# A change to a kernel

A Trainium2 kernel in Tile. Each change is traced through the code before it is run; then its result is given, and at the end why.

## The inputs

From the reference program:

~~~python
D_MODEL = 1024
BATCH = 1
SEQ = 512
DEPTH = 4
N_MIXERS = 4
N_A = (DEPTH + 3) // 4
N_B = (DEPTH + 2) // 4
N_C = (DEPTH + 1) // 4
N_D = DEPTH // 4
HEAD_DIM = 64
NORM_EPS = 1e-5
FFN_HIDDEN = ((8 * D_MODEL + 3 * 256 - 1) // (3 * 256)) * 256
RW_HEADS = D_MODEL // HEAD_DIM
RW_N = HEAD_DIM
RW_DECAY_LORA = 64
RW_AAA_LORA = 64
RW_GATE_LORA = 128
RW_GN_EPS = 64e-5
SW_Q_HEADS = 16
SW_KV_HEADS = 2
SW_GROUP = SW_Q_HEADS // SW_KV_HEADS
SW_WINDOW = 128
SW_BLOCK = 128
ROPE_THETA = 10000.0
SG_CHUNK = 128
SG_WIDTH = 2 * D_MODEL
SG_GROUPS = 16
SG_GROUP_DIM = SG_WIDTH // SG_GROUPS
GLA_HEADS = 4
GLA_DK = D_MODEL // 2
GLA_DV = D_MODEL
GLA_HK = GLA_DK // GLA_HEADS
GLA_HV = GLA_DV // GLA_HEADS
GLA_GATE_LORA = 16
GLA_TAU = 16.0
GLA_CHUNK = 64
kernel_name = 'hybrid_interleaved_rwkv7_swa_sgu_gla'
~~~

The reference program's inputs, by name, type and shape:

~~~text
x: float32 [1, 512, 1024]
positions: int32 [1, 512]
norm_mix: float32 [4, 1024]
norm_ffn: float32 [4, 1024]
ffn_w_in: float32 [4, 1024, 5632]
ffn_w_out: float32 [4, 2816, 1024]
norm_final: float32 [1024]
rw_mu: float32 [1, 6, 1024]
rw_w_rkv: float32 [1, 3, 1024, 1024]
rw_w0: float32 [1, 1024]
rw_w1: float32 [1, 1024, 64]
rw_w2: float32 [1, 64, 1024]
rw_a0: float32 [1, 1024]
rw_a1: float32 [1, 1024, 64]
rw_a2: float32 [1, 64, 1024]
rw_g1: float32 [1, 1024, 128]
rw_g2: float32 [1, 128, 1024]
rw_k_k: float32 [1, 1024]
rw_k_a: float32 [1, 1024]
rw_r_k: float32 [1, 16, 64]
rw_gn_g: float32 [1, 1024]
rw_gn_b: float32 [1, 1024]
rw_w_o: float32 [1, 1024, 1024]
sw_w_qkv: float32 [1, 1024, 1280]
sw_b_qkv: float32 [1, 1280]
sw_sinks: float32 [1, 16]
sw_w_o: float32 [1, 1024, 1024]
sw_b_o: float32 [1, 1024]
sg_w_in: float32 [1, 1024, 4096]
sg_b_in: float32 [1, 4096]
sg_ln_g: float32 [1, 2048]
sg_ln_b: float32 [1, 2048]
sg_w_s: float32 [1, 16, 128, 128]
sg_b_s: float32 [1, 16, 128]
sg_w_o: float32 [1, 2048, 1024]
sg_b_o: float32 [1, 1024]
gla_w_in: float32 [1, 1024, 3088]
gla_w_a2: float32 [1, 16, 512]
gla_b_a: float32 [1, 512]
gla_gn_g: float32 [1, 1024]
gla_w_o: float32 [1, 1024, 1024]
~~~

## The kernel

This version passes the check below. Parts that the changes do not touch are left out, as marked.

~~~python
import bisect
import math
import re
from contextlib import ExitStack
import concourse.bass as bass
import concourse.tile as tile
from concourse import mybir
F32 = mybir.dt.float32
F32R = mybir.dt.float32r
I32 = mybir.dt.int32
AF = mybir.ActivationFunctionType
ALU = mybir.AluOpType
AX = mybir.AxisListType
PSUM = bass.MemoryType.PSUM
P = 128
S = 512
D = 1024
KT = D // P
HID = 2816
# ... lines 20 to 24 left out
WIDTHS = (512, 512, 512, 512, 384, 384)
# ... lines 26 to 32 left out
class View:
    def __init__(self, buf, dims, p0, lo, steps):
        self.buf, self.dims, self.p0, self.lo, self.steps = buf, dims, p0, lo, steps
# ... lines 36 to 42 left out
        return math.prod(n for n, _ in self.dims[1:])
# ... lines 44 to 51 left out
        dims, p0, lo = [], self.p0, self.lo
# ... lines 53 to 62 left out
    def rearrange(self, pattern, **sizes):
        left, right = [[g.strip("()").split() for g in re.findall(r"\([^)]*\)|\S+", x)] for x in pattern.split("->")]
        at = {}
        for g, (n, s) in zip(left, self.dims):
            known = math.prod(sizes.get(w, 1) for w in g)
            for w in reversed(g):
                m = sizes[w] if w in sizes else n // known
                at[w] = (m, s)
                s *= m
        dims = []
        for g in right:
            n, s = at[g[-1]]
            for w in reversed(g[:-1]):
                assert at[w][0] == 1 or at[w][1] == n * s, pattern
                n *= at[w][0]
            dims.append((n, s))
        return self.derive(dims, lambda t: t.rearrange(pattern, **sizes))
    def unsqueeze(self, axis):
        return self.derive(self.dims[:axis] + [(1, 0)] + self.dims[axis:], lambda t: t.unsqueeze(axis))
    def to_broadcast(self, shape):
        return self.derive([(n, s if n == m else 0) for (m, s), n in zip(self.dims, shape)], lambda t: t.to_broadcast(shape))
# ... lines 84 to 130 left out
    def tile(self, shape, dtype, name):
        b = Buf(self, shape, dtype, name)
        self.bufs_made.append(b)
        dims, s = [], 1
        for n in reversed(shape[1:]):
            dims.insert(0, (n, s))
            s *= n
        return View(b, [(shape[0], 0)] + dims, 0, 0, ())
# ... lines 139 to 145 left out
class Program:
# ... lines 147 to 150 left out
        self.tc, self.ops, self.last = tc, [], None
        nc = tc.nc
        self.tensor, self.vector, self.scalar = Engine(self, "PE", nc.tensor), Engine(self, "DVE", nc.vector), Engine(self, "ACT", nc.scalar)
# ... lines 154 to 158 left out
    def add(self, eng, call, cost, lat):
# ... lines 160 to 170 left out
        self.last = op
        return op
    def record(self, eng, what, args, kw):
# ... lines 174 to 190 left out
        for v, w in [(v, False) for v in reads] + [(v, True) for v in writes]:
# ... lines 192 to 196 left out
            p0, p1, lo, hi = v.box()
# ... lines 198 to 212 left out
        columns = sum(v.free() == 1 and v is not views[0] and n > 1 for v in views)
# ... lines 214 to 373 left out
        for _ in range(n):
# ... lines 375 to 391 left out
    def count(self, work, span, t, cost, columns):
# ... lines 393 to 396 left out
        part = min(1.0, ((n + 1) * span - t) / cost)
# ... lines 398 to 407 left out
class K:
    def __init__(self, prog, d, es):
# ... lines 410 to 412 left out
        self.sm = self.pool("sm", 2)
        self.ps = self.pool("ps", 8, space=PSUM)
        nc, c = self.nc, self.const
        self.ident = c.tile([P, P], F32, name="ident")
# ... lines 417 to 435 left out
    def weight_pools(self, raw, part, es=None, **kw):
# ... lines 437 to 459 left out
        for n, (r, _) in vec_rows().items():
# ... lines 461 to 468 left out
    def pair(self):
        return self.slot(F32R), self.slot(F32R)
    def bank(self):
        return self.ps.tile([P, S], F32, name="ps")
    def weights(self, view, nk, n, pool=False):
        nc = self.nc
        raw = self.wr.tile([P, 1024], F32, name="wraw")
        hi = self.wh.tile([P, 1024], F32R, name="whi")
        lo = self.wl.tile([P, 1024], F32R, name="wlo")
# ... lines 478 to 487 left out
    def mm3(self, out, ah, al, bh, bl, start, stop):
        mm = self.nc.tensor.matmul
        mm(out, ah, bh, start=start, stop=False, skip_group_check=True)
        mm(out, ah, bl, start=False, stop=False, skip_group_check=True)
        mm(out, al, bh, start=False, stop=stop, skip_group_check=True)
    def gemm(self, w, x, evac, ncol=P):
        ps = self.bank()
        hi, lo = self.weights(w, KT, ncol)
# ... lines 496 to 506 left out
        runs = [ks[i:i + 2] for i in range(0, len(ks), 2)]
# ... lines 508 to 525 left out
    def finish(self, half, nh):
# ... lines 527 to 529 left out
        for b in bs:
            sq = self.slot()
# ... lines 532 to 560 left out
    def parts(self, ts):
        out = []
        for t in ts:
            n = t.shape[-1]
            hi, lo = self.pair()
# ... lines 566 to 587 left out
        for _ in range(3):
# ... lines 589 to 591 left out
    def rcol(self, b0=0, b1=NB):
        nc = self.nc
        ms, col = [self.sm.tile([P, NB], F32, name=n)[:, :b1 - b0] for n in ("ms", "rcol")]
# ... lines 595 to 599 left out
    def token_squares(self):
        nc = self.nc
        ss, ms = self.sm.tile([P, 2 * NB], F32, name="ss2"), self.sm.tile([P, NB], F32, name="ms")
        st, mv = self.lay.tile([P, 2, 6], F32, name="xst"), self.lay.tile([P, 2], F32, name="xmv")
# ... lines 604 to 619 left out
    def rstd(self, ms=None):
        nc = self.nc
        if ms is None:
            col = self.rcol()
        else:
            col = self.sm.tile([P, NB], F32, name="rcol")
# ... lines 626 to 629 left out
        bc = self.slot()
# ... lines 631 to 633 left out
        nc.scalar.copy(bc, ps)
        return ps, bc
# ... lines 636 to 651 left out
    def ffn(self, i, g_next):
        nc, d = self.nc, self.d
        col = self.rcol()
        neg = self.sm.tile([P, NB], F32, name="ncol")
        nc.vector.tensor_scalar(neg, col, -1.0, None, op0=ALU.mult)
# ... lines 657 to 659 left out
        for n, part in enumerate(PARTS):
            gs = {}
            for kh, j in enumerate(part):
                w = d['ffn_w_a'][i, j] if j < 4 else d['ffn_w_b'][i, j - 4]
                blocks.append((n, kh, gs, self.hidden(w, WIDTHS[j], x, col, neg, gs, kh)))
        for m, (n, kh, gs, steps) in enumerate(blocks):
            for _ in steps:
                pass
            if kh:
                if m + 1 < len(blocks):
                    for _ in range(2):
# ... lines 671 to 674 left out
        at = {v: k for k, v in self.LEFT.items()}
        return self.parts(q[at[key]] if key in at else self.combine(q, key))
    def out_fast(self, *a):
        for _ in self.out_steps(*a):
            pass
    def out_steps(self, w, nsub, x, last):
# ... lines 681 to 683 left out
        for name, ps in self.seven(w, S, x, nsub):
            for half, nh, sign in where[name]:
# ... lines 686 to 688 left out
                if last and name in ('m2', 'm6', 'm7', 'm4'):
                    self.finish(half, nh)
            yield
    def seven(self, w, W, x, nsub=4, rows=False):
        nc = self.nc
        m = 1024 // W
        us = [(k, min(m, nsub - k)) for k in range(0, nsub, m)] if rows else [(k, min(2, nsub - k)) for k in range(0, nsub, 2)]
        def load(q):
            t = []
            for k, n in us:
                raw = self.wr.tile([P, 1024], F32, name="wraw")[:, :n * W]
                nc.sync.dma_start(raw, w[q][:, k * W:(k + n) * W])
                t.append(raw)
            return t
        def add(a, q):
            for (k, n), t in zip(us, a):
                nc.gpsimd.dma_start(t, w[q][:, k * W:(k + n) * W], accum_op=ALU.add)
        def mm(key, ps, raw, first, last):
            xs = x(key)
            for u, (k0, n) in enumerate(us):
                hi = self.wh.tile([P, 1024], F32R, name="whi")[:, :n * W]
                lo = self.wl.tile([P, 1024], F32R, name="wlo")[:, :n * W]
                self.split(raw[u], hi, lo)
                if rows:
                    for j in range(W // P):
                        for k in range(n):
                            xh, xl = xs[(k0 + k) // 2]
                            t = slice((k0 + k) % 2 * 256, (k0 + k) % 2 * 256 + 256)
                            c = slice(k * W + j * P, k * W + (j + 1) * P)
                            self.mm3(ps[:, j * 256:(j + 1) * 256], hi[:, c], lo[:, c], xh[:, t], xl[:, t],
                                     first and k0 + k + j == 0, last and k0 + k == nsub - 1)
                    continue
                for b in range(2):
                    for k in range(n):
                        if callable(xs):
                            (xh, xl), t = xs(k0 + k), slice(b * P, (b + 1) * P)
                        else:
                            (xh, xl), t = xs[u], slice(k * 256 + b * P, k * 256 + (b + 1) * P)
                        c = slice(k * W, (k + 1) * W)
                        self.mm3(ps[b], xh[:, t], xl[:, t], hi[:, c], lo[:, c], first and k0 + k == 0, last and k0 + k == nsub - 1)
        banks = lambda: self.bank() if rows else [self.bank()[:, :W] for _ in range(2)]
        a = load(0)
        p = banks()
        mm('x11', p, a, True, True)
# ... lines 733 to 735 left out
        mm('x12', s, e, True, True)
        yield 'm2', s
        b = load(2)
        add(b, 0)
        r = banks()
        mm('s5', r, b, True, True)
        yield 'm5', r
        c = load(3)
        add(b, 3)
        t = banks()
        mm('s3', t, c, True, True)
        yield 'm3', t
        add(c, 2)
        mm('s6', p, b, False, True)
        yield 'm6', p
        mm('s7', p, c, False, True)
        yield 'm7', p
        add(b, 1)
        mm('x22', p, b, False, True)
        yield 'm4', p
    def hidden(self, w, W, x, col, neg, gs, kh):
        nc = self.nc
        got, gate = {}, {}
        def copy(ps):
            e = [self.slot()[:, :W] for _ in range(2)]
            for b in range(2):
                nc.scalar.copy(e[b], ps[b])
            return e
        def give(up, half):
# ... lines 765 to 767 left out
            for j0 in range(0, W // P, 2):
                ps = self.bank()
                n = min(2, W // P - j0)
                for j in range(n):
                    for b in range(2):
                        nc.tensor.transpose(ps[:, (j * 2 + b) * P:(j * 2 + b + 1) * P], up[b][:, (j0 + j) * P:(j0 + j + 1) * P], self.ident)
                t = self.more()[:, :n * 256]
                nc.scalar.copy(t, ps[:, :n * 256])
                gs.setdefault((kh, half), []).append(t)
        for name, ps in self.seven(w, W, x):
            if name in ('m1', 'm5'):
                got[name] = copy(ps)
            elif name == 'm2':
                gate[0] = got['m1']
                for b in range(2):
                    nc.vector.tensor_add(gate[0][b], ps[b], gate[0][b])
                    nc.scalar.activation(gate[0][b], gate[0][b], AF.Silu, scale=col[:, b:b + 1])
            elif name == 'm3':
                got[name] = [self.slot()[:, :W] for _ in range(2)]
# ... lines 787 to 795 left out
            else:
                gate[1] = [self.slot()[:, :W] for _ in range(2)]
                for b in range(2):
                    nc.scalar.activation(gate[1][b], ps[b], AF.Silu, scale=col[:, b + 2:b + 3])
                give(got['m5'], 1)
            yield
    def out_proj(self, w, x, last=True):
        for nh in range(2):
            c = slice(nh * S, nh * S + S)
            def ev(b, ps):
                self.nc.vector.tensor_add(self.h[b][:, c], ps, self.h[b][:, c])
                if last and b % 2:
                    self.finish(b // 2, nh)
            self.gemm_tok(w, nh * S, x, ev, last and nh == 1 and len(x) >= 4)
    def rope_tables(self):
# ... lines 811 to 820 left out
        for nm, off in (("cos", 0.25), ("sin", 0.0)):
            n = self.slot()
            nc.vector.tensor_scalar(n, ang, 0.15915494309189535, off, op0=ALU.mult, op1=ALU.add)
            nc.vector.tensor_scalar(n, n, magic, None, op0=ALU.add)
            nc.vector.tensor_scalar(n, n, magic, off, op0=ALU.subtract, op1=ALU.subtract)
            r = self.slot()
            nc.vector.scalar_tensor_tensor(r, n, -6.28125, ang, op0=ALU.mult, op1=ALU.add)
            nc.vector.scalar_tensor_tensor(r, n, -0.0019350051879882812, r, op0=ALU.mult, op1=ALU.add)
            nc.vector.scalar_tensor_tensor(r, n, -3.0199159819567e-07, r, op0=ALU.mult, op1=ALU.add)
            nc.vector.tensor_scalar(r, r, 3.1415925, -3.1415925, op0=ALU.min, op1=ALU.max)
            nc.scalar.activation(r, r, AF.Sin)
            res.append(r)
# ... lines 833 to 836 left out
    def rwkv(self, g, g_next, slots):
        nc, d = self.nc, self.d
        ex, inner, early, wide, tall = [ExitStack() for _ in range(5)]
        keepers = self.pool("rk", 16, ex)
        self.rw = self.pool("rw", 1, inner)
        one = lambda name, dt=F32, w=S: self.rw.tile([P, w], dt, name=name)
        vt = [[one(f"v{b}{c}") for c in range(2)] for b in range(NB)]
        twa, tg = one("twa"), one("tg")
        lp = self.pool("lp", 2, inner)
        keep, sel, rs = one("keep"), one("sel", w=30), one("kkrs", w=NB * 16)
# ... lines 847 to 854 left out
        nc.vector.memset(sel, 0.0)
        nc.vector.memset(sel[:64, 14:15], 1.0)
        nc.vector.memset(sel[64:, 15:16], 1.0)
        near, rbc = self.rstd(ms)
        xx = []
        def mixed(c, k):
            t = tp.tile([P, S], F32, name="t")
            x = xp.tile([P, S], F32R, name="slot"), xp.tile([P, S], F32R, name="slot")
            nc.vector.scalar_tensor_tensor(t, xx[k], v['rw_mu'](c * KT + k), hn[k], op0=ALU.mult, op1=ALU.add)
            self.split(t, *x)
            return x
        def lora(c, w, m, out, f):
            hi, lo = self.weights(w, KT, m)
            ps = self.bank()
            for k in range(KT):
                self.mm3(ps[:m], hi[:, k, :], lo[:, k, :], *mixed(c, k), k == 0, k == KT - 1)
            nc.scalar.activation(out, ps[:m], f)
        rf, kf = [[keepers.tile([P, S], F32, name="rk") for _ in range(KT)] for _ in range(2)]
        ps = [self.bank() for _ in range(KT)]
        for k in range(KT):
# ... lines 875 to 878 left out
            nc.vector.tensor_scalar(b[:, 0:1], hn[k][:, 0:1], -1.0, None, op0=ALU.mult)
            xx.append(b)
            hi, lo = self.weights(d['rw_w_k'][k * P:(k + 1) * P, :], 1, D)
            x = mixed(2, k)
            for n in range(KT):
                c = slice(n * P, (n + 1) * P)
                self.mm3(ps[n], hi[:, 0, c], lo[:, 0, c], *x, k == 0, k == KT - 1)
        for n in range(KT):
            nc.scalar.copy(kf[n], ps[n])
        heads = self.bank()
        for n in range(KT):
            sq = tp.tile([P, S], F32, name="t")
            nc.scalar.activation(sq, kf[n], AF.Square, scale=v['rw_k_k'](n))
            nc.tensor.matmul(heads[:16], sel[:, 14 - 2 * n:30 - 2 * n], sq, start=n == 0, stop=n == KT - 1)
        x = [mixed(0, k) for k in range(KT)]
        for n in range(KT):
            self.gemm(d['rw_w_r'][n], x, lambda ps: nc.scalar.copy(rf[n], ps))
            if n == 1:
                hs = tp.tile([P, S], F32, name="t")
                nc.scalar.copy(hs[:16], heads[:16])
                ps = self.bank()
                for b in range(NB):
                    nc.tensor.transpose(ps[:, b * 16:(b + 1) * 16], hs[:16, b * P:(b + 1) * P], self.ident[:16, :16])
                hc = self.sm.tile([P, NB * 16], F32, name="kkss")
                nc.vector.tensor_scalar(hc, ps[:, :NB * 16], 1e-24, None, op0=ALU.max)
                self.rsqrt(rs, hc)
            if n == 0:
                lora(1, d['rw_w1'], 64, twa[:64], AF.Tanh)
            if n == 2:
                lora(4, d['rw_a1'], 64, twa[64:], AF.Identity)
            if n == 4:
                lora(5, d['rw_g1'], P, tg, AF.Sigmoid)
        x = [mixed(3, k) for k in range(KT)]
        tall.close()
        cp = self.pool("cp", 1, early)
        mk = cp.tile([P, 7 * 64 + 1], F32, name="mk")
        nc.sync.dma_start(mk, d['rw_masks'])
        m = lambda j: mk[:, j * 64:(j + 1) * 64]
        self.mk = dict(prod=mk[:, :2 * P], low=(m(4), m(5)), b16=m(6), odd=mk[:, 7 * 64:])
# ... lines 918 to 926 stand in the diff
        def ahead(n):
            cs = slice(n * 256, n * 256 + 256)
            wa, g2 = lp.tile([P, 256], F32, name="wa"), lp.tile([P, 256], F32, name="g2")
            nc.sync.dma_start(wa[:64], d['rw_w2'][0][:, cs])
            nc.sync.dma_start(wa[64:], d['rw_a2'][0][:, cs])
            nc.sync.dma_start(g2, d['rw_g2'][0][:, cs])
            half = slice((n % 2) * 256, (n % 2) * 256 + 256)
            sb = dict(n=n, pairs=(2 * n, 2 * n + 1), cs=cs, wa=wa, g2=g2, v=[vt[b][n // 2][:, half] for b in range(NB)])
            subs.append(sb)
            self.rwkv_prepare(sb, rf, kf, twa, keep, sel, rs, ka1)
            for hf in range(2):
                self.rwkv_products(sb, hf)
            self.rwkv_inverse(sb)
            self.rwkv_direct(sb)
        ahead(0)
        for c in range(2):
            self.gemm_tok(d['rw_w_v'], c * S, x, lambda b, ps: nc.scalar.copy(vt[b][c], ps))
        wide.close()
        self.pl.update({m: self.pool(m, c, late, side="right") for m, c in LATE})
        oo = []
        for n in range(4):
            if n < 3 and ORDER:
                ahead(n + 1)
            sb = subs[n]
            sb['oo'] = [(keepers.tile([P, S], F32R, name="rk"), keepers.tile([P, S], F32R, name="rk")) for _ in range(2)]
            oo += sb['oo']
            self.rwkv_chain(sb, tg)
            if n < 3 and not ORDER:
                ahead(n + 1)
        self.load_h()
        self.rwkv_out_proj(oo, 0, 6)
        late.close()
        early.close()
        inner.close()
        self.stream(slots)
        self.begin(g_next)
        self.out_proj(d['rw_w_o'][6 * P:, :], oo[6:])
        ex.close()
    def rwkv_out_proj(self, oo, k0, k1):
        nc = self.nc
        W = 256
        for n in range(D // W):
            c = slice(n * W, (n + 1) * W)
            ps = [self.bank() for _ in range(2)]
            for k in range(k0, k1, 2):
                raw, hi, lo = self.part("et"), self.part("et", F32R), self.part("et", F32R)
                nc.sync.dma_start(raw.rearrange("p (k n) -> p k n", k=2), self.d['rw_w_o'][k * P:(k + 2) * P, c].rearrange("(k p) n -> p k n", p=P))
                nc.scalar.copy(hi, raw)
                nc.vector.tensor_sub(lo, raw, hi)
                for b in range(NB):
                    o, t = ps[b // 2][:, (b % 2) * W:(b % 2 + 1) * W], slice(b * P, (b + 1) * P)
                    for j in range(2):
                        r = slice(j * W, (j + 1) * W)
                        xh, xl = oo[k + j]
                        self.mm3(o, xh[:, t], xl[:, t], hi[:, r], lo[:, r], k + j == k0 and b % 2 == 0, k + j == k1 - 1)
            for b in range(NB):
                nc.vector.tensor_add(self.h[b][:, c], ps[b // 2][:, (b % 2) * W:(b % 2 + 1) * W], self.h[b][:, c])
    def part(self, name, dt=F32, w=S):
        p = self.pl[name]
        return p.tile([P, w], dt, name="slot" if p is self.big else name)
    def rwkv_prepare(self, sb, rf, kf, twa, keep, sel, rs, ka1):
        nc, v = self.nc, self.v
        C, G = 64, 2
        NC = S // C
        DEC = math.exp(-0.5)
        col = lambda j: slice(j * P, (j + 1) * P)
        sb['pend'] = pend = self.sm.tile([P, G, NC], F32, name="pend")
        sb['bonus'] = bonus = self.sm.tile([P, NB, G, 2], F32, name="bonus")
        sb['qk'], sb['kb'], sb['kn'] = [], [], []
        rs3 = rs.rearrange("p (b j) -> p b j", b=NB)
        ew = []
        for i, p in enumerate(sb['pairs']):
            sw, a = self.part("ew"), self.part("ew")
            ew.append((sw, a))
            for t, q, nm in ((sw, slice(0, 64), 'rw_w0'), (a, slice(64, P), 'rw_a0')):
                ps = self.bank()
                nc.tensor.matmul(ps, sb['wa'][q, col(i)], twa[q], start=True, stop=True)
                nc.scalar.activation(t, ps, AF.Sigmoid, bias=v[nm](p))
        for i, p in enumerate(sb['pairs']):
            sw, a = ew[i]
            qk, kb = [self.hp.tile([P, 2 * S], F32, name="h") if sb['n'] % 2 == 0 else self.part("qk", w=2 * S) for _ in range(2)]
            sb['qk'].append(qk)
            sb['kb'].append(kb)
# ... lines 1010 to 1012 left out
            e, ei, kk, wide, kn = [self.part("et") for _ in range(5)]
            nc.vector.tensor_tensor_scan(sw, keep, sw, 0.0, op0=ALU.mult, op1=ALU.add)
            nc.scalar.activation(e, sw, AF.Exp, scale=-DEC)
            nc.scalar.activation(ei, sw, AF.Exp, scale=DEC)
            nc.scalar.copy(wide.rearrange("p (b h d) -> p b h d", b=NB, h=2), rs3[:, :, 2 * p:2 * p + 2].unsqueeze(3).to_broadcast([P, NB, 2, 64]))
            nc.vector.tensor_copy(pend[:, i, :], self.blocks(e, NC)[:, :, C - 1])
            ps = self.bank()
            for b in range(NB):
                nc.tensor.transpose(ps[:, col(b)], wide[:, col(b)], self.ident)
            nc.vector.scalar_tensor_tensor(kk, kf[p], v['rw_k_k'](p), ps, op0=ALU.mult, op1=ALU.mult)
            nc.vector.tensor_mul(inner(qk)[:, :, :, 1:], nat(kk)[:, :, :, 1:], nat(e)[:, :, :, :C - 1])
            nc.vector.tensor_copy(inner(qk)[:, :, :, 0], nat(kk)[:, :, :, 0])
            nc.scalar.activation(kn, a, AF.Identity, scale=v['rw_k_a'](p), bias=ka1[:, p:p + 1])
# ... lines 1026 to 1030 left out
            nc.vector.tensor_mul(outer(qk), nat(rf[p]), nat(e))
            sb['kn'].append(kn)
        ps = self.bank()
        for i in range(G):
            nc.tensor.matmul(ps[:4], sel[:, 14 - 2 * i:18 - 2 * i], sb['kn'][i], start=i == 0, stop=i == G - 1)
        row = self.part("et")
        nc.scalar.copy(row[:4], ps[:4])
        ps = self.bank()
        for b in range(NB):
            nc.tensor.transpose(ps[:, b * 4:b * 4 + 4], row[:4, col(b)], self.ident[:4, :4])
        nc.vector.tensor_copy(bonus.rearrange("p b g h -> p (b g h)"), ps[:, :16])
    def rwkv_products(self, sb, hf):
        nc, mk = self.nc, self.mk
        two = lambda t: t.rearrange("p (b c) -> p b c", b=2)
        if hf == 0:
            sb['pr'] = self.part("pr" if sb['n'] % 2 else "pa", w=8 * S)
        for i in range(2):
            ps = [self.bank(), self.bank()]
            for c in range(4):
                t = slice((hf * 4 + c) * P, (hf * 4 + c + 1) * P)
                for h in range(2):
                    q = slice(h * 64, (h + 1) * 64)
                    nc.tensor.matmul(ps[h][:, c * P:(c + 1) * P], sb['kb'][i][q, t], sb['qk'][i][q, t], start=c == 0, stop=True, skip_group_check=True)
            for h in range(2):
                j = hf * 4 + i * 2 + h
                nc.vector.tensor_mul(two(sb['pr'][:, j * S:(j + 1) * S]), two(ps[h]), mk['prod'].unsqueeze(1).to_broadcast([P, 2, 2 * P]))
    def rwkv_inverse(self, sb):
        nc, mk = self.nc, self.mk
        col = lambda j: slice(j * P, (j + 1) * P)
        zx = self.part("et")
# ... lines 1061 to 1064 left out
        for k in range(4):
            r, o = slice(k * 32, k * 32 + 32), k % 2 * 32 + (P if k < 2 else 64)
            nc.vector.scalar_tensor_tensor(zx4[r, :, 0, :], z3[r, o + 16:o + 32, :], mk['odd'][r], z3[r, o:o + 16, :],
                                           op0=ALU.mult, op1=ALU.add)
        n, tt, tmp = self.part("et"), self.part("et"), self.part("et")
# ... lines 1070 to 1072 left out
        for i in range(1, 16):
            w = tmp[:, :2 * i * i].rearrange("p (b j m) -> p b j m", b=2, j=i)
            nc.vector.tensor_mul(w, n4[:, i, :, :i].unsqueeze(2).to_broadcast([P, 2, i, i]), t4[:, :, :i, :i])
            nc.vector.tensor_reduce(t4[:, :, :i, i], w, axis=AX.X, op=ALU.add)
        tx = self.part("et")
        nc.vector.transpose(tx, tt)
        tu = tx.rearrange("p (j u) -> p u j", j=16)
        b16 = mk['b16'].rearrange("p (b j) -> p b j", b=4).unsqueeze(1).to_broadcast([P, 8, 4, 16])
        eight = lambda t: t.rearrange("p (u c) -> p u c", u=8)
        halves = [(slice(0, 64), j) for j in range(8)], [(slice(64, P), j) for j in range(8)]
        blocks = [x for pair in zip(*halves) for x in pair]
        part = lambda t, r, j: t[r, j * 64:(j + 1) * 64]
        sb['inv'] = []
        for k in range(2):
            zk = lambda r, j: z[r, k * 2048 + j * 256 + (64 if r.start else P):][:, :64]
            t0, u = self.part("mt"), self.part("mt")
            src = tu[:, k * 8:k * 8 + 8, :].unsqueeze(2).to_broadcast([P, 8, 4, 16])
            nc.vector.tensor_mul(t0.rearrange("p (u b j) -> p u b j", u=8, b=4), src, b16)
            for lv in range(2):
                ps = self.bank()
                for r, j in blocks:
                    nc.tensor.matmul(part(ps, r, j), part(t0 if lv == 0 else u, r, j), self.ident[r, r], start=True, stop=True)
                if lv == 0:
                    nc.scalar.copy(u, ps)
                else:
                    t0 = self.part("mt")
                    nc.scalar.copy(t0, ps)
                ps = self.bank()
                for r, j in blocks:
                    nc.tensor.matmul(part(ps, r, j), zk(r, j), part(t0, r, j), start=True, stop=True)
                q = self.part("mt")
                nc.vector.tensor_mul(eight(q), eight(ps), mk['low'][lv].unsqueeze(1).to_broadcast([P, 8, 64]))
                ps = self.bank()
                for r, j in blocks:
                    nc.tensor.matmul(part(ps, r, j), part(q, r, j), part(u, r, j), start=True, stop=True)
                u2 = self.part("iv" if lv else "mt")
                nc.vector.tensor_add(u2, u, ps)
                u = u2
            sb['inv'].append(u)
    def rwkv_direct(self, sb):
        nc = self.nc
        for i in range(2):
            ps = [self.bank() for _ in range(2)]
            for bb in range(2):
                kt, tp = self.part("mt"), self.bank()
                for j in range(4):
                    t = (bb * 4 + j) * P
                    nc.tensor.transpose(tp[:, j * P:(j + 1) * P], sb['qk'][i][:, t:t + P], self.ident)
                nc.scalar.copy(kt, tp)
                for b in range(2):
                    for h in range(2):
                        for c, ru in ((0, slice(64, P)), (1, slice(0, 64))):
                            o, j = (b * 2 + c) * P + h * 64, i * 4 + h * 2 + b
                            nc.tensor.matmul(ps[c][h * 64:(h + 1) * 64, (bb * 2 + b) * 64:(bb * 2 + b + 1) * 64], kt[ru, o:o + 64],
                                             sb['inv'][bb][ru, j * 64:(j + 1) * 64], start=True, stop=True)
            inner = sb['qk'][i].rearrange("p (b x c) -> p b x c", b=NB, x=4)
            for c in range(2):
                nc.scalar.copy(inner[:, :, 1 + c, :], ps[c][:, :NB * 64].rearrange("p (b c) -> p b c", b=NB))
    def rwkv_chain(self, sb, tg):
        nc, mk = self.nc, self.mk
        C, G, W = 64, 2, 256
        col = lambda j: slice(j * P, (j + 1) * P)
        hc = lambda i, h: slice(i * P + h * 64, i * P + (h + 1) * 64)
        mm = lambda *a, **k: nc.tensor.matmul(*a, skip_group_check=True, **k)
# ... lines 1137 to 1224 stand in the diff
    def row(self, ap, n=S):
        t = self.slot()
        self.nc.sync.dma_start(t[:, :n], ap.partition_broadcast(P).rearrange("p o n -> p (o n)"))
        return t[:, :n]
    def blocks(self, t, n=NB):
        return t.rearrange("p (b c) -> p b c", b=n)
    def swa(self, g_next):
        nc, d, v = self.nc, self.d, self.v
        w = d['sw_w_qkv']
        x = self.operand()
        cos, sin = self.rope_tables()
        sink = self.lay.tile([P, 16], F32, name="sink")
        nc.sync.dma_start(sink, d['sw_sinks'].partition_broadcast(P).rearrange("p o s -> p (o s)"))
        mask = self.lay.tile([P, 2, P], F32, name="mask")
        nc.gpsimd.memset(mask, 0.0)
        nc.gpsimd.affine_select(mask[:, 0, :], mask[:, 0, :], [[1, P]], ALU.is_gt, -1e30, base=0, channel_multiplier=-1)
        nc.gpsimd.affine_select(mask[:, 1, :], mask[:, 1, :], [[-1, P]], ALU.is_ge, -1e30, base=0, channel_multiplier=1)
        _, rbc = self.rstd()
        self.add_row(d['sw_b_o'])
        self.begin(g_next)
        def project(n, dst):
            def ev(ps):
                nc.vector.tensor_mul(dst, ps, rbc)
                nc.scalar.activation(dst, dst, AF.Identity, bias=v['sw_b_qkv'](n))
            self.gemm(w[n], x, ev)
        def rope(src, dst):
            t, rot = self.slot(), self.slot()
            for j in range(4):
                nc.sync.dma_start(rot[j * 32:j * 32 + 32], src[(j ^ 1) * 32:(j ^ 1) * 32 + 32])
            nc.gpsimd.tensor_mul(t, src, cos)
            nc.vector.tensor_mul(dst, rot, sin)
            nc.vector.tensor_add(dst, dst, t)
        kr, kk = self.slot(), self.slot()
        project(8, kr)
        rope(kr, kk)
        kd = [self.slot(), self.slot()]
        for j in range(2):
            for o in range(2):
                nc.scalar.copy(kd[j][o * 64:(o + 1) * 64, :], kk[j * 64:(j + 1) * 64, :])
        vr, vt = self.slot(), self.slot()
        project(9, vr)
        ps = self.bank()
        for b in range(NB):
            nc.tensor.transpose(ps[:, b * P:(b + 1) * P], vr[:, b * P:(b + 1) * P], self.ident)
        nc.vector.tensor_copy(vt, ps)
        oo = [self.pair() for _ in range(KT)]
        for kv in range(2):
            q = []
            for n in range(4):
                qr = self.slot()
                q.append(self.slot())
# ... lines 1276 to 1280 left out
    def attend(self, kv, b, q, kd, vt, sink, mask, oo):
        nc = self.nc
        lo = 0 if b else 1
        t = slice(b * P, (b + 1) * P)
        sc = [self.slot() for _ in range(4)]
        s4 = [s.rearrange("p (i k c) -> p i k c", i=2, k=2) for s in sc]
        sv = lambda h: s4[(h % 2) * 2 + h // 4][:, (h // 2) % 2, lo:, :]
        mx, nm, sm, se = [self.sm.tile([P, 8], F32, name=n) for n in ("mx", "nm", "smx", "se")]
        pick = lambda m, par, j: m[:, 4 * j + par:4 * j + par + 3:2]
        for j in range(2):
            ps = [self.bank().rearrange("p (i k c) -> p i k c", i=2, k=2) for _ in range(2)]
            for i in range(2):
                for par in range(2):
                    hs = slice(par * 64, (par + 1) * 64)
                    nc.tensor.matmul(ps[par][:, i, lo:, :], q[j * 2 + i][hs, t], kd[hs, (b - 1 + lo) * P:(b + 1) * P], start=True, stop=True)
            for par in range(2):
                sj = s4[par * 2 + j][:, :, lo:, :]
                nc.vector.scalar_tensor_tensor(sj, ps[par][:, :, lo:, :], 0.125, mask[:, lo:, :].unsqueeze(1).to_broadcast([P, 2, 2 - lo, P]),
                                               op0=ALU.mult, op1=ALU.add)
                nc.vector.tensor_reduce(pick(mx, par, j), sj, axis=AX.XY, op=ALU.max)
# ... lines 1301 to 1304 left out
        for h in range(8):
            nc.scalar.activation(sv(h), sv(h), AF.Exp, bias=nm[:, h:h + 1], accum_out=sm[:, h:h + 1])
        nc.vector.tensor_add(sm, sm, se)
        nc.vector.reciprocal(sm, sm)
        for par in range(2):
            for j in range(2):
                w = (2 - lo) * P
                sj = sc[par * 2 + j].rearrange("p (i w) -> p i w", i=2)[:, :, lo * P:]
                nc.gpsimd.tensor_mul(sj, sj, pick(sm, par, j).unsqueeze(2).to_broadcast([P, 2, w]))
        po = self.bank()
        for kb in range(lo, 2):
            pT = [self.slot(), self.slot()]
            for par in range(2):
                pp = self.bank()
                for i in range(4):
                    nc.tensor.transpose(pp[:, i * P:(i + 1) * P], s4[par * 2 + i // 2][:, i % 2, kb, :], self.ident)
                nc.scalar.copy(pT[par], pp)
# ... lines 1322 to 1326 left out
    def sgu(self, g_next):
# ... lines 1328 to 1331 left out
        tok = lambda nh, half: lambda k: tuple(t[:, half * 256:half * 256 + 256] for t in x[nh * 4 + k])
        def keys(key):
            if key not in made:
                made[key] = tok(*at[key]) if key in at else self.parts(self.combine(raw, key))
            return made[key]
        at = {v: k for k, v in self.LEFT.items()}
# ... lines 1338 to 1340 left out
        col, rbc = self.rstd()
        self.begin(g_next)
        st = self.lay.tile([P, NB, 4, 6], F32, name="st")
        vt = [[self.slot() for _ in range(4)] for _ in range(NB)]
        wst = [self.more() for _ in range(4)]
        neg = self.sm.tile([P, NB], F32, name="ncol")
        nc.vector.tensor_scalar(neg, col, -1.0, None, op0=ALU.mult)
        for blk in range(2):
            bb = [self.row(d['sg_b_in'][:, W2 + c * S:W2 + (c + 1) * S]) for c in (2 * blk, 2 * blk + 1)]
            for name, ps in self.seven(d['sg_w_v'][blk], S, keys):
                first = name in ('m1', 'm5', 'm4')
                last = name in ('m2', 'm6', 'm7', 'm4')
                for b in range(2):
                    for t, j in {'m1': [(b, 0)], 'm2': [(b, 0)], 'm5': [(b, 1), (b + 2, 1)], 'm3': [(b, 1)], 'm6': [(b, 1)], 'm7': [(b + 2, 1)],
                                 'm4': [(b + 2, 0)]}[name]:
                        o = vt[t][2 * blk + j]
                        nc.vector.scalar_tensor_tensor(o, ps[b], (neg if j else col)[:, t:t + 1], bb[j] if first else o, op0=ALU.mult, op1=ALU.add)
                        if last:
                            nc.scalar.activation(o, o, AF.Gelu)
                            nc.vector.bn_stats(st[:, t, 2 * blk + j, :], o)
        for c in range(4):
# ... lines 1362 to 1364 left out
            for j in range(4):
                nc.tensor.transpose(ps[:, j * P:(j + 1) * P], wr[:, j * P:(j + 1) * P], self.ident)
            nc.vector.tensor_mul(self.blocks(wst[c]), self.blocks(ps), up.unsqueeze(1).to_broadcast([P, 4, P]))
        mv = self.lay.tile([P, NB, 2], F32, name="mv")
        for b in range(NB):
            nc.vector.bn_aggr(mv[:, b, :], st[:, b, :, :])
        var = self.lay.tile([P, NB], F32, name="var")
        rs = self.lay.tile([P, NB], F32, name="lrs")
        nc.vector.tensor_scalar(var, mv[:, :, 1], EPS, None, op0=ALU.add)
        self.rsqrt(rs, var)
        shift = self.lay.tile([P, NB], F32, name="shift")
        nc.vector.scalar_tensor_tensor(shift, mv[:, :, 0], -1.0, rs, op0=ALU.mult, op1=ALU.mult)
        for c in range(4):
            for b in range(NB):
                o = vt[b][c]
                if b >= 2:
                    nc.scalar.activation(o, o, AF.Identity, scale=rs[:, b:b + 1], bias=shift[:, b:b + 1])
                else:
                    nc.vector.tensor_scalar(o, o, mv[:, b, 0:1], rs[:, b:b + 1], op0=ALU.subtract, op1=ALU.mult)
        shared = {}
        def gate(g, ys):
            u, sv = self.slot(), self.slot()
            def ev(ps):
                nc.vector.tensor_mul(u, ps, rbc)
                nc.scalar.activation(u, u, AF.Gelu, bias=v['sg_b_u'](g))
            self.gemm(d['sg_w_u'][g], x, ev)
            if g % 4 == 0:
                bs, rows, tbs = [self.slot() for _ in range(3)]
                nc.sync.dma_start(bs, d['sg_b_s'][:, g:g + 4, :].partition_broadcast(P).rearrange("p o g t -> p (o g t)"))
                ps = self.bank()
                nc.tensor.matmul(ps, self.onec.to_broadcast([P, P]), wst[g // 4], start=True, stop=True)
                nc.scalar.copy(rows, ps)
                shared['row'] = bs, rows, tbs
            bs, rows, tbs = shared['row']
            gs = slice((g % 4) * P, (g % 4 + 1) * P)
# ... lines 1400 to 1403 left out
            nc.vector.scalar_tensor_tensor(tb, rows[:, gs], v['sg_ln_b'](g), bs[:, gs], op0=ALU.mult, op1=ALU.add)
            nc.vector.scalar_tensor_tensor(self.blocks(sv), self.blocks(ps), v['sg_ln_g'](g), tb.unsqueeze(1).to_broadcast([P, NB, P]),
                                           op0=ALU.mult, op1=ALU.add)
            kh, j = g % 8 // 4, g % 4
            for half in range(2):
                t = slice(half * 256, half * 256 + 256)
                if j % 2 == 0:
                    ys.setdefault((kh, half), []).append(self.slot())
# ... lines 1412 to 1435 left out
    def gla(self, g_next):
        nc, d, v = self.nc, self.d, self.v
        H, DV, C = 4, 256, 64
        NC = S // C
# ... lines 1440 to 1449 left out
        col, rbc = self.rstd()
# ... lines 1451 to 1453 left out
        neg = self.sm.tile([P, NB], F32, name="ncol")
        nc.vector.tensor_scalar(neg, col, -1.0, None, op0=ALU.mult)
        scale = lambda t, c: (neg if c else col)[:, t:t + 1]
        self.begin(g_next)
        al = self.slot()[:16, :]
        hi, lo = self.weights(d['gla_w_al'], KT, 16)
        ps = self.bank()
        for half in range(2):
            for k in range(KT):
                xh, xl = whole[half][k // 4][k % 4 // 2]
                t = slice(k % 2 * 256, k % 2 * 256 + 256)
                self.mm3(ps[:16, half * 256:half * 256 + 256], hi[:, k, :], lo[:, k, :], xh[:, t], xl[:, t], half + k == 0, k == KT - 1)
        nc.vector.tensor_mul(al, ps[:16], rbc[:16])
        q, at, kt = [], [], []
        dc = self.lay.tile([P, H, NC], F32, name="dc")
        twos = lambda t: t.rearrange("p (j c) -> p j c", c=2)
        def scores(pr):
            two, kh = [], []
            for half in range(2):
                u = pr * 2 + half
                t, z, eb, ei = [self.slot() for _ in range(4)]
                ps = self.bank()
                for i in range(2):
                    hd, c = pr * 2 + i, slice(i * 256, i * 256 + 256)
                    nc.tensor.matmul(ps[:, c], wa[:, hd * P:(hd + 1) * P], al[:, half * 256:half * 256 + 256], start=i == 0, stop=True,
                                     skip_group_check=True)
                for i in range(2):
                    hd, c = pr * 2 + i, slice(i * 256, i * 256 + 256)
                    nc.vector.tensor_scalar(z[:, c], ps[:, c], v['gla_b_a'](hd), 0.0, op0=ALU.add, op1=ALU.min)
                    nc.scalar.activation(t[:, c], ps[:, c], AF.Abs, bias=v['gla_b_a'](hd))
                nc.scalar.activation(t, t, AF.Exp, scale=-1.0)
                nc.scalar.activation(t, t, AF.Ln, bias=1.0)
                nc.vector.tensor_sub(z, z, t)
                nc.vector.tensor_tensor_scan(t, keep, z, 0.0, op0=ALU.mult, op1=ALU.add)
                nc.scalar.activation(eb, t, AF.Exp, scale=1.0 / 16)
                nc.scalar.activation(ei, t, AF.Exp, scale=-1.0 / 16)
                nc.vector.tensor_copy(dc[:, u, :], self.blocks(eb, NC)[:, :, C - 1])
                d2 = twos(dc[:, u, :])
                first = self.sm.tile([P, NB], F32, name="dc0")
                nc.vector.tensor_copy(first, d2[:, :, 0])
                nc.vector.tensor_mul(d2[:, :, 0], d2[:, :, 0], d2[:, :, 1])
                for e, r in ((eb, rbq), (ei, rbk)):
                    nc.gpsimd.tensor_mul(self.blocks(e, 2), self.blocks(e, 2), r[:, half * 256:half * 256 + 256].unsqueeze(1).to_broadcast([P, 2, 256]))
                two.append((eb, ei, first))
                q.append(self.more())
                at.append(self.more())
                kt.append(self.more())
                kh.append(self.slot())
            q0, q1 = self.slot(), self.slot()
            def att(half):
# ... lines 1504 to 1506 left out
                nc.scalar.copy(chunk(q[u], 0), chunk(near, 0))
# ... lines 1508 to 1542 left out
        for _ in range(LEAD):
# ... lines 1544 to 1582 left out
        part = lambda ts, hd, b: ts[hd // 2 * 2 + b // 2][:, (hd % 2 * 2 + b % 2) * P:][:, :P]
        def attend(b):
            po = [self.bank(), self.bank()]
            ss, rs = self.sm.tile([P, H], F32, name="ss"), self.sm.tile([P, H], F32, name="grs")
            new = [self.slot(), self.slot()] if b < NB - 1 else None
            for hd in range(H):
# ... lines 1589 to 1603 left out
                sq = self.slot()
# ... lines 1605 to 1642 left out
    def store(self):
        nc = self.nc
        for half in range(2):
            col = self.rcol(half * 2, half * 2 + 2)
# ... lines 1647 to 1676 left out
def arrays(inputs):
# ... lines 1678 to 1697 left out
    block = lambda w, j: quarters(w, (0, D // 2), (starts[j], HID + starts[j]), WIDTHS[j])
    a['ffn_w_a'] = np.stack([np.stack([block(w, j) for j in range(4)]) for w in w_in])
    a['ffn_w_b'] = np.stack([np.stack([block(w, j) for j in (4, 5)]) for w in w_in])
    part = lambda w, p: quarters(w, (starts[p[0]], starts[p[1]]), (0, S), S)
# ... lines 1702 to 1716 left out
    half = (0, D // 2)
# ... lines 1718 to 1738 left out
    for n, st in enumerate(stages):
# ... lines 1740 to 1774 left out
~~~

## The check

Each version is built for the chip and then run in the instruction-level simulator with its race detector on. The run must end, and the outputs must be finite and agree with the reference within bounds. A version can fail by a data race, a semaphore race, a deadlock, NaN or inf, wrong values, a read of memory that it has not written, or a refusal by the build. The simulator fills memory that was never written with NaN and refuses most reads of bytes that still belong to an earlier tile. Tile gives a tile its slot at its first write; tiles of one tag take their slots in the order in which the code first writes them, while other ready work may be reordered; a deadlock over slots is found when the kernel is built.

## Change 1, to the kernel above

~~~diff
--- before.py
+++ after.py
@@ -918,9 +918,13 @@
         ka1 = cp.tile([P, KT], F32, name="ka1")
         for p in range(KT):
             nc.vector.tensor_scalar(ka1[:, p:p + 1], v['rw_k_a'](p), -1.0, 1.0, op0=ALU.mult, op1=ALU.add)
-        self.st = [[cp.tile([P, 256], F32, name=f"st{c}{j}") for j in range(3)] for c in range(2)]
-        for t in self.st[0] + self.st[1]:
-            nc.gpsimd.memset(t, 0.0)
+        self.st = [[cp.tile([P, P], F32, name=f"st{c}{j}") for j in range(3)] for c in range(2)]
+        self.sel = sel
+        self.center = cp.tile([P, P], F32, name="center")
+        nc.vector.memset(self.center, 0.0)
+        for h in (slice(0, 64), slice(64, P)):
+            nc.vector.memset(self.center[h, h], -1.0 / 64)
+        nc.vector.tensor_add(self.center, self.center, self.ident)
         self.pl = {n: self.pool(n, c, early) for n, c in EARLY}
         late, subs = ExitStack(), []
         self.pl["et"] = self.pl["mt"] = xp
@@ -1137,88 +1141,102 @@
         lo, hi = slice(0, 64), slice(64, P)
         halves = (lo, hi), (hi, lo)
         heads = [(i, h) for i in range(G) for h in range(2)]
-        block = lambda t, h: t.rearrange("p (g x c) -> p g x c", g=G, x=2)[h * 64:(h + 1) * 64, :, h, :]
+        half = lo, hi
+        hd = lambda i: slice(i * 64, (i + 1) * 64)
+        pair = lambda t: t.rearrange("p (i d) -> p i d", i=G)
         st = None
         for b in range(NB):
             unit = lambda i, h: i * 4 + h * 2 + b % 2
             pc = lambda i, h, c, q: sb['pr'][:, (b // 2) * 2048 + unit(i, h) * 256 + c * P + q * 64:][:, :64]
             inv = lambda i, h: sb['inv'][b // 2][:, unit(i, h) * 64:(unit(i, h) + 1) * 64]
-            ab, xb = self.bank(), self.bank()
+            ab = self.bank()
             for i, h in heads:
                 for c, (rv, ru) in enumerate(halves):
                     mm(ab[ru, hc(i, h)], pc(i, h, c, 1 - c)[rv], sb['v'][b][rv, hc(i, h)], start=i + h == 0, stop=True)
             w1 = self.part("wu", w=W)
             nc.scalar.copy(w1, ab[:, :W])
-            for i, h in heads:
-                for c, (rv, ru) in enumerate(halves):
-                    mm(xb[:, c * W:(c + 1) * W][ru, hc(i, h)], inv(i, h)[ru], w1[ru, hc(i, h)], start=i + h == 0, stop=False)
             tok = self.part("tok")
             ps = self.bank()
             for c in range(2):
                 for i in range(G):
                     nc.tensor.transpose(ps[:, col(c * 2 + i)], sb['kb'][i][:, col(b * 2 + c)], self.ident)
             nc.scalar.copy(tok, ps)
+            ub = [self.bank() for _ in range(2)]
+            for i, h in heads:
+                for c, (rv, ru) in enumerate(halves):
+                    mm(ub[h][ru, hd(i)], inv(i, h)[ru], w1[ru, hc(i, h)], start=i == 0, stop=st is None and c == 0)
             if b % 2 == 0:
-                y = self.part("out")
+                yf = self.part("out")
+            vus, sts = [], []
             for c, (rv, ru) in enumerate(halves):
                 last = b == NB - 1 and c == 1
-                x = xb[:, c * W:(c + 1) * W]
                 vu = self.part("vu", w=W)
                 nc.scalar.copy(vu[rv], sb['v'][b][rv])
+                if st is not None:
+                    for i, h in heads:
+                        mm(ub[h][ru, hd(i)], sb['qk'][i][half[h], (b * 4 + 1 + c) * 64:][:, :64], st[half[h], hd(i)], start=False, stop=True)
+                for h in range(2):
+                    nc.scalar.copy(vu.rearrange("p (i h d) -> p h i d", i=G, h=2)[ru, h], pair(ub[h][:, :P])[ru])
+                vus.append(vu)
+                sts.append(st)
                 if not last:
-                    pb = self.bank()[:, :W]
+                    pb = self.bank()
                     if st is not None:
-                        for i in range(G):
-                            mm(pb[:, col(i)], self.ident, st[:, col(i)], start=i == 0, stop=False)
-                if st is not None:
-                    for i in range(G):
-                        mm(x[:, col(i)], sb['qk'][i][:, col(b * 2 + c)], st[:, col(i)], start=False, stop=False)
-                nc.scalar.copy(vu[ru], x[ru])
-                if not last:
-                    for i in range(G):
-                        mm(pb[:, col(i)], tok[:, col(c * 2 + i)], vu[:, col(i)], start=st is None and i == 0, stop=True)
-                    ns = self.st[sb['n'] % 2][(2 * b + c) % 3]
-                    for h in range(2):
-                        pend = sb['pend'][h * 64:(h + 1) * 64, :, 2 * b + c].unsqueeze(2).to_broadcast([64, G, 64])
-                        nc.vector.tensor_mul(block(ns, h), block(pb, h), pend)
+                        for h in range(2):
+                            mm(pb[half[h], :P], self.ident[:, half[h]], st, start=True, stop=False)
+                    for i, h in heads:
+                        mm(pb[half[h], hd(i)], tok[:, col(c * 2 + i)][:, half[h]], vu[:, hc(i, h)], start=st is None and i == 0, stop=True)
+                    st = self.st[sb['n'] % 2][(2 * b + c) % 3]
+                    nc.vector.tensor_mul(pair(st), pair(pb[:, :P]), sb['pend'][:, :, 2 * b + c].unsqueeze(2).to_broadcast([P, G, 64]))
+            y = self.bank()
+            for c in range(2):
+                ty = lambda i: slice(i * P + c * 64, i * P + (c + 1) * 64)
                 for i, h in heads:
-                    mm(x[rv, hc(i, h)], pc(i, h, c, c), vu[:, hc(i, h)], start=False, stop=True)
-                nc.scalar.copy(y[rv, (b % 2) * W:(b % 2 + 1) * W], x[rv])
-                if not last:
-                    st = ns
+                    mm(y[half[h], ty(i)], vus[c][:, hc(i, h)], pc(i, h, c, c), start=c + i == 0, stop=sts[c] is None)
+                if sts[c] is not None:
+                    for i, h in heads:
+                        mm(y[half[h], ty(i)], sts[c][half[h], hd(i)], sb['qk'][i][half[h], (b * 4 + 3 * c) * 64:][:, :64], start=False, stop=True)
+            nc.scalar.copy(yf.rearrange("p (i t) -> p i t", i=G)[:, :, b % 2 * P:][:, :, :P], y[:, :W].rearrange("p (i t) -> p i t", i=G))
             if b % 2:
-                self.rwkv_out(sb, b // 2, y, tg)
+                self.rwkv_out(sb, b // 2, yf, tg)
     def rwkv_out(self, sb, hf, y, tg):
         nc = self.nc
         H, W = 8, 256
-        hd = lambda t: t.rearrange("p (h c) -> p h c", h=H)
         bc = lambda t, n=H: t.unsqueeze(2).to_broadcast([P, n, 64])
-        mean, var, rs = [self.sm.tile([P, H], F32, name=n) for n in ("gmean", "gvar", "grs8")]
+        var, rs = [self.sm.tile([P, H], F32, name=n) for n in ("gvar", "grs8")]
         sq, bv = self.part("out"), self.part("out")
         for j in range(2):
             b = hf * 2 + j
             bo = sb['bonus'][:, b].rearrange("p g h -> p (g h)")
             four = lambda t: t.rearrange("p (h c) -> p h c", h=4)
             nc.gpsimd.tensor_mul(four(bv[:, j * W:(j + 1) * W]), four(sb['v'][b]), bc(bo, 4))
-        nc.vector.tensor_reduce(mean, hd(y), axis=AX.X, op=ALU.add)
-        nc.vector.tensor_scalar(mean, mean, 1.0 / 64, None, op0=ALU.mult)
-        nc.vector.tensor_sub(hd(y), hd(y), bc(mean))
-        nc.scalar.activation(sq, y, AF.Square)
-        nc.vector.tensor_reduce(var, hd(sq), axis=AX.X, op=ALU.add)
-        nc.vector.tensor_scalar(var, var, 1.0 / 64, 64e-5, op0=ALU.mult, op1=ALU.add)
+        yc = self.bank()
+        nc.tensor.matmul(yc, self.center, y, start=True, stop=True)
+        nc.scalar.activation(sq, yc, AF.Square)
+        nc.scalar.copy(y, yc)
+        vs = self.bank()
+        for j in range(4):
+            nc.tensor.matmul(vs[:, j * 2:j * 2 + 2], sq[:, j * P:(j + 1) * P], self.sel[:, 14:16], start=j == 0, stop=True, skip_group_check=True)
+        nc.vector.tensor_scalar(var, vs[:, :H], 1.0 / 64, 64e-5, op0=ALU.mult, op1=ALU.add)
         self.rsqrt(rs, var)
-        nc.vector.tensor_mul(hd(y), hd(y), bc(rs))
-        yt, bt, gt = [self.bank() for _ in range(3)]
-        for t, x in ((yt, y), (bt, bv)):
-            for i in range(2):
-                for j in range(2):
-                    nc.tensor.transpose(t[:, (i * 2 + j) * P:(i * 2 + j + 1) * P], x[:, j * W + i * P:j * W + (i + 1) * P], self.ident)
+        rt = self.bank()
+        for j in range(4):
+            for h in range(2):
+                nc.tensor.matmul(rt[h * 64:(h + 1) * 64, j * P:(j + 1) * P], rs[:, j * 2 + h:j * 2 + h + 1].to_broadcast([P, 64]), self.ident,
+                                 start=j == 0, stop=True, skip_group_check=True)
         o = self.part("out")
-        for i, p in enumerate(sb['pairs']):
-            c = slice(i * W, (i + 1) * W)
+        both = [(p, slice(i * W, (i + 1) * W)) for i, p in enumerate(sb['pairs'])]
+        for p, c in both:
+            nc.vector.scalar_tensor_tensor(o[:, c], rt[:, c], self.v['rw_gn_g'](p), y[:, c], op0=ALU.mult, op1=ALU.mult)
+        bt = self.bank()
+        for i in range(2):
+            for j in range(2):
+                nc.tensor.transpose(bt[:, (i * 2 + j) * P:(i * 2 + j + 1) * P], bv[:, j * W + i * P:j * W + (i + 1) * P], self.ident)
+        for p, c in both:
+            nc.vector.scalar_tensor_tensor(o[:, c], bt[:, c], self.v['rw_gn_b'](p), o[:, c], op0=ALU.add, op1=ALU.add)
+        gt = self.bank()
+        for i, (p, c) in enumerate(both):
             nc.tensor.matmul(gt[:, c], sb['g2'][:, i * P:(i + 1) * P], tg[:, hf * W:(hf + 1) * W], start=True, stop=True)
-            nc.scalar.activation(o[:, c], yt[:, c], AF.Identity, scale=self.v['rw_gn_g'](p), bias=self.v['rw_gn_b'](p))
-        nc.vector.tensor_add(o, o, bt)
         nc.vector.tensor_mul(o, o, gt)
         for i in range(2):
             self.split(o[:, i * W:(i + 1) * W], sb['oo'][i][0][:, hf * W:(hf + 1) * W], sb['oo'][i][1][:, hf * W:(hf + 1) * W])
~~~

### Trace

**Step 1, the diff in order.**
- Setup: the six `st{c}{j}` tiles shrink from `[P, 256]` to `[P, P]` and lose their memset. `self.sel` is set, and a new `center` tile `[P, P]` is added in pool `cp`.
- `rwkv_chain`: `xb` is replaced by two banks `ub[h]`, written after `tok`. State becomes `st[half[h], hd(i)]`. `vus`/`sts` are kept per block. The output is built transposed in a bank `y` and copied to `yf` (tag `out`).
- `rwkv_out`: the mean uses a matmul with `center`, the variance a matmul with `sel[:, 14:16]`, and the scale goes through `rt`. The banks are `yc`, `vs`, `rt`, `bt`, `gt`. `gmean` is gone.

**Step 2, setup.** Are unwritten state bytes read now that the memset is gone? The only writer is `tensor_mul(pair(st), ...)`, whose view is `[P, 2, 64]`, all 128 columns on all partitions. The old block-diagonal zeros are no longer read, because reads take `st[half[h], hd(i)]` or the whole `st`. `center` gets 0 everywhere, -1/64 on two 64×64 blocks, then `ident` added, giving I - blockmean, which is symmetric. Pool `cp` falls from 6×1024 to 6×512 bytes and gains 512, so it shrinks. `sel` is in pool `rw`, closed with `inner` only after all chains.

**Step 3, `ub` bits.** `heads` is (0,0),(0,1),(1,0),(1,1). With `start=i == 0`, `ub[h]` gets a clear at i=0 for c=0 (`ru`=64:128) and for c=1 (`ru`=0:64). These are separate quadrants, so neither clear wipes the other. For i=1 the columns 64:128 have clear bits and are overwritten. The later state matmuls use `start=False` on columns whose bits are set, so they add.

**Step 4, which query columns.** `rwkv_direct` writes `inner[:, :, 1 + c, :]`, so x=1 belongs to c=0 and x=2 to c=1. The old code's `col(b * 2 + c)` gave x0,x1 for c=0 and x2,x3 for c=1, with `ru` rows from x1 or x2 and `rv` rows from x0 or x3. The new offset `(b * 4 + 1 + c) * 64` is x1, x2, and `(b * 4 + 3 * c) * 64` is x0, x3. For b=3, c=1 the second ends at column 1024 = 2S. The offsets agree.

**Step 5, row tiles in one bank.** The inverse matmul for c=0, h=0 contracts on partitions 64:128 and writes `ub[0][64:]`. The state matmul contracts on 0:64 and adds to the same bank and quadrants. Can these overlap? The Trainium skill's PSUM page says two row tiles writing one bank × quadrant collide, and that software must order them.

At b=0 there is no state for c=0. For c=1 the state comes through `vu`, `pb` and the DVE multiply, after ACT has read `ub`, so the inverse matmuls are complete. For b≥1, c=0 the inverse sequence ends (1,0)c0 → ub0 upper, (1,0)c1, (1,1)c0 → ub1 upper, (1,1)c1. Then state (0,0) goes to ub0 upper. The last ub0-upper inverse write is followed by (1,1)c0 on the same array tile, so that stream must be through the tile before (1,1)c0 feeds. State (0,1) writes ub1 upper from rows 64:128, the same row tile as its inverse. The skill's TensorE page also has matmuls start and complete in program order. No printed semaphore separates the pair at b≥1, c=0, so some risk remains, but the bank per `h` keeps adjacent writes apart.

**Step 6, `vu` and state, by trips.** b=0, c=0: `vu[:64]` is copied from v, `vu[64:]` from both `ub[h]` through `p (i h d) -> p h i d`, covering columns i*128+h*64. All 128 rows are written before `tok` and `y` matmuls read them. `pb` at `st is None` starts at i=0 for each h; i=1 overwrites. At c=1, `ident[:, half[h]]` copies the state rows with `start=True` in each half, then `tok` adds to it. The `pend` broadcast is `[P, 2, 64]`, with one PSUM input, which is legal. b=3, c=1 skips the update.

Is a state overwritten before `y` reads it? Block b reads steps 2b-1 and 2b. Step 2b+2 reuses index (2b-1)%3, but is written after block b's `y` in the code, and Tile tracks the write-after-read.

**Step 7, the `y` bank.** `start=c + i == 0` clears the lower half for h=0 and the upper for h=1 at first use. Columns `i*128 + c*64` are then first overwritten by the full-height matmul and added to by the state matmul. The state row tile h writes only half h, so row tiles do not share a quadrant. The product is `vu.T @ pc`, the transpose of the old `pc.T @ vu`. The copy puts it at columns i*256 + (b%2)*128 of `yf`; two blocks fill all 512.

**Step 8, `rwkv_out` values.** `yc` = `center` times y, 512 columns, one bank. `vs[:, 2j:2j+2]` sums squares per token over each 64-channel half, since sel columns 14 and 15 are those halves; eight columns are written and eight read. `rt[m, n]` = sum over k of rs[k]·ident[k, n] = rs[n] for half h; only j=0 clears, once per half. The zero-step stationary operand resembles `self.onec.to_broadcast([P, P])` in `sgu`. In `o`, `rt*g*y`, then `bt + b + o`, then `*gt`: the old formula regrouped, with j = i*2+block matching in `y`, `rt`, `bt` and `gt`. Each DVE instruction has one PSUM tensor.

**Step 9, slots.** Two `vu` tiles are now live until `y`. With one slot, c=1's copy would wait for a `y` matmul that is written after c=1's `tok` matmuls into `pb`: a deadlock if PE kept the written order. The counts in `EARLY`/`LATE` are left out, so this is not decided here. For tag `out`, the writes run `yf`, `bv`, `sq`, `o`. The old order needed `sq` while y and `bv` were live, as the `yt` bank came before `bt` and depended on `sq`; hence at least three slots. Now `o` is written while y and `bv` live, but `sq` ends at the `vs` matmuls, which precede `o`, and slots come from a free pool.

Banks: within a block the order is `ab`, `ps`, `ub0`, `ub1`, `pb`, `pb`, `y`. Only `ub` spans several steps; eight banks leave room, and every earlier bank is released without needing a later one.

**Step 10, weighing.** Indices, bits and algebra close. What remains is the unseen `vu` count and the row-tile sequence in `ub[0]`. The riskiest access is the state matmul into `ub[h][ru, hd(i)]`; its ordering rests on in-order matmuls with (1,1)c0 between, and its values on the bits set by `start=i == 0`. The forecast is that the version passes, a slot deadlock being the next most likely result.

Verdict before the run: it passes the check (chance of passing: 75 in 100).

### Result

The version failed with a data race.

~~~text
PsumBankConflict: PSUM bank conflict (core 0): PE WRITE(ps_3544) and the earlier PE WRITE(ps_3544) both use PSUM bank 3, partitions 64-95, and nothing orders them: the earlier instruction is PE instruction #1906 and engine PE is only synchronized with PE instructions through #1901. PSUM collision: two Tensor Engine matmuls from different row tiles (stationary operands at SBUF partitions 64 and 0, tiling mode 64x64) write the same PSUM bank quadrant (partitions 64-127 and 64-127) without ordering. The PE array runs different row tiles of one tiling mode concurrently; on trn2 this is NRT error 1004 (PSUM_COLLISION) at 4 or more fp32 columns per matmul and silently wrong sums at 1-2 columns.
Prior Instruction I-3549 :  PE Matmult out=[dt.float32@ps_3544_set+32832:[[512, 64], [1, 64]]] in=[dt.float32@wu_3404_set+16512:[[256, 64], [1, 64]], dt.float32@iv_2744_set+33024:[[512, 64], [1, 64]]] start_tensor_calc=False stop_tensor_calc=False tile_size=(64, 64) tile_position=(64, 64) 
Current Instruction I-3551 :  PE Matmult wait:S[DVE_49]>=453 out=[dt.float32@ps_3544_set+32768:[[512, 64], [1, 64]]] in=[dt.float32@st10_3393_set:[[128, 64], [1, 64]], dt.float32@qk_2185_set+576:[[1024, 64], [1, 64]]] start_tensor_calc=False stop_tensor_calc=True tile_size=(64, 64) tile_position=(0, 64) 
~~~

## Trying a fix

Step 5 found this pair, then let queue order excuse it: I-3549 is inverse (1,0)c0, rows 64, into `ub[0][64:]`; I-3551 is state (0,0) at b=2, c=0 (576 = 9·64), rows 0. Separate inverse and state banks, summed by VectorE, remove every such pair.

~~~diff
--- before.py
+++ after.py
@@ -1162,8 +1162,8 @@
                     nc.tensor.transpose(ps[:, col(c * 2 + i)], sb['kb'][i][:, col(b * 2 + c)], self.ident)
             nc.scalar.copy(tok, ps)
-            ub = [self.bank() for _ in range(2)]
+            xb = self.bank()
             for i, h in heads:
                 for c, (rv, ru) in enumerate(halves):
-                    mm(ub[h][ru, hd(i)], inv(i, h)[ru], w1[ru, hc(i, h)], start=i == 0, stop=st is None and c == 0)
+                    mm(xb[ru, hc(i, h)], inv(i, h)[ru], w1[ru, hc(i, h)], start=i + h == 0, stop=True)
             if b % 2 == 0:
                 yf = self.part("out")
@@ -1173,9 +1173,12 @@
                 vu = self.part("vu", w=W)
                 nc.scalar.copy(vu[rv], sb['v'][b][rv])
+                nc.scalar.copy(vu[ru], xb[ru, :W])
                 if st is not None:
+                    ub = [self.bank() for _ in range(2)]
                     for i, h in heads:
-                        mm(ub[h][ru, hd(i)], sb['qk'][i][half[h], (b * 4 + 1 + c) * 64:][:, :64], st[half[h], hd(i)], start=False, stop=True)
-                for h in range(2):
-                    nc.scalar.copy(vu.rearrange("p (i h d) -> p h i d", i=G, h=2)[ru, h], pair(ub[h][:, :P])[ru])
+                        mm(ub[h][ru, hd(i)], sb['qk'][i][half[h], (b * 4 + 1 + c) * 64:][:, :64], st[half[h], hd(i)], start=i == 0, stop=True)
+                    for h in range(2):
+                        vh = vu.rearrange("p (i h d) -> p h i d", i=G, h=2)[ru, h]
+                        nc.vector.tensor_add(vh, pair(ub[h][:, :P])[ru], vh)
                 vus.append(vu)
                 sts.append(st)
~~~

Each quadrant of `xb` now takes products from row half `ru` only, and each `ub[h]` from row half h only, so no two row tiles share a bank quadrant in either. The sum is unchanged, and `tensor_add` has one PSUM input. The patch takes more of the eight banks, but each is released without a later one, so a slot deadlock looks unlikely. A hidden second fault in `rwkv_out`, not yet reached by the run, weighs more. Chance of passing: 79 in 100.

The patched version passed the check.

The pass confirms that separate `xb` and `ub` banks leave no race that the check sees, and that the slots suffice; the patched version was not run on a chip. The patch cures the fault: no two row tiles share a quadrant of either. It gives up summing inverse and state in PSUM, for ten bank tiles in a full block instead of seven and two VectorE adds per state step, one for each h. The feared second fault in `rwkv_out` did not show. That the first run had not yet reached `rwkv_out` was not shown: `st10` belongs to an odd `n`, and in written order the calls for `n` = 0 and for block 1 of the same `n` come before this pair.

## Why change 1 failed

The deciding rule is in the message and in the Trainium skill's PSUM page: different row tiles of one tiling mode may not write one bank × quadrant unordered, even at disjoint columns. On a chip the pair could do harm if the two overlap, since each matmul writes 64 columns and that page measured error 1004 at four or more. The kernel before the change also put inverse and state into one bank, but its state matmul took all 128 partitions, so no second 64-row tile wrote any one quadrant of it.

The trace in hindsight. Step 5's "That stream must be through the tile before (1,1)c0 feeds" rested on in-order matmuls. The PSUM page it had just cited leaves ordering different row tiles to software, and the Trainium skill's TensorE page shows matmuls of different row tiles running concurrently, about 4 ns apart at the start. In-order start and completion still let the two overlap.

"The bank per `h` keeps adjacent writes apart" gives this pair no protection: inverse and state of h=0 share `ub[0]`. The assumed neighbours were not checked either. `Program` collects `ops` with `cost` and `lat`, and the lines that issue them are left out, so written order need not be issue order, and the ids leave room for one instruction between. That reading of the ids is likely, not certain.

The contraction ranges `inv(i, h)[ru]` and `st[half[h], hd(i)]`, for h=0 with `ru` = 64:128, showed the conflict before the run.

The slot deadlock suspected in step 9 is not borne out: the patched version also keeps two `vu` tiles until `y`, and it builds. Step 9's "every earlier bank is released without needing a later one" was false for change 1: `ub` is held until the state of c=1 is added, and that state comes through c=0's `pb`, which is first written after `ub`. No deadlock followed, since the build went through.

To carry over. When a change narrows a matmul's contraction to part of the partitions, list for each PSUM bank × quadrant the row tile of every matmul that writes it. Two different row tiles of one tiling mode there need a wait or an explicit drain between them, or separate banks as in the patch, since disjoint columns and PE program order do not order them.
